# A change to a kernel

A Trainium2 kernel in Tile for eight cores. Each change is traced through the code before it is run; then its result is given, and at the end why.

## The inputs

From the reference program:

~~~python
D_MODEL = 2048
BATCH = 1
SEQ = 256
DEPTH = 2
HEAD_DIM = 128
N_HEADS_TOTAL = D_MODEL // HEAD_DIM
N_HEADS_C = N_HEADS_TOTAL // 4
N_HEADS_A = (N_HEADS_TOTAL - N_HEADS_C) // 2
N_HEADS_B = N_HEADS_TOTAL - N_HEADS_C - N_HEADS_A
DIFF_QK_DIM = HEAD_DIM // 2
WIDTH_A = N_HEADS_A * HEAD_DIM
WIDTH_B = N_HEADS_B * HEAD_DIM
WIDTH_C = N_HEADS_C * HEAD_DIM
MIX_WIDTH = WIDTH_A + WIDTH_B + WIDTH_C
IN_COLS = 3 * WIDTH_A + 3 * WIDTH_B + 2 * WIDTH_C
DILATION_PATTERNS = ((128, 1), (512, 4), (2048, 16))
BLK = 128
CHUNK = 128
ROPE_THETA = 500000.0
ROPE_FRACTION = 4
FFN_DIM = 5632
CONV_WIDTH = 3
EPS = 1e-6
kernel_name = "hybrid_dilated_diff_sgu_convffn"
_first_inputs = setup_float32
_narrow_inputs = setup_float32
~~~

The reference program's inputs, by name, type and shape, before any split over the cores:

~~~text
x: bfloat16 [1, 256, 2048]
norm_mix: bfloat16 [2, 2048]
w_in: bfloat16 [2, 2048, 5632]
lambda_q1: bfloat16 [2, 64]
lambda_k1: bfloat16 [2, 64]
lambda_q2: bfloat16 [2, 64]
lambda_k2: bfloat16 [2, 64]
diff_subln: bfloat16 [2, 128]
sgu_ln_g: bfloat16 [2, 512]
sgu_ln_b: bfloat16 [2, 512]
sgu_w: bfloat16 [2, 4, 128, 128]
sgu_b: bfloat16 [2, 4, 128]
w_out: bfloat16 [2, 2048, 2048]
norm_ffn: bfloat16 [2, 2048]
w_up: bfloat16 [2, 2048, 11264]
conv_w: bfloat16 [2, 3, 11264]
conv_b: bfloat16 [2, 11264]
w_down: bfloat16 [2, 5632, 2048]
norm_final: bfloat16 [2048]
~~~

## The kernel

This version passes the check below. Parts that the changes do not touch are left out, as marked.

~~~python
import math
import numpy as np
import concourse.bass as bass
from concourse import mybir
ALU = mybir.AluOpType
AF = mybir.ActivationFunctionType
AX = mybir.AxisListType
BF = mybir.dt.bfloat16
F32 = mybir.dt.float32
P = 128
NC = 8
D = 2048
S = 256
KT = D // P
# ... lines 15 to 27 left out
def _tables():
    def rope(head_dim):
        rd = head_dim // 4
        inv = 1.0 / (500000.0 ** (np.arange(0, rd, 2, dtype=np.float64) / rd))
        ang = np.arange(S, dtype=np.float64)[:, None] * inv[None, :]
        return np.cos(ang).T, np.sin(ang).T
# ... lines 34 to 56 left out
    mask = -np.concatenate([full[:, :P, :P], full[:, P:, :]], axis=2)
# ... lines 58 to 73 left out
    mf = np.concatenate([mask[kinds], flags], axis=2)
    return trig.astype(np.float32), mf.astype(np.float32)
def kernel(tc, ins, outs):
    import ml_dtypes
    nc = tc.nc
    V, A, G, T, SY = nc.vector, nc.scalar, nc.gpsimd, nc.tensor, nc.sync
# ... lines 80 to 87 left out
    with (
        tc.tile_pool(name="wts", bufs=1) as wts,
        tc.tile_pool(name="cst", bufs=1) as cst,
        tc.tile_pool(name="net", bufs=1) as net,
        tc.tile_pool(name="act", bufs=2) as act,
        tc.tile_pool(name="pacc", bufs=3, space=bass.MemoryType.PSUM) as pacc,
        tc.tile_pool(name="psc", bufs=1, space=bass.MemoryType.PSUM) as psc,
        tc.tile_pool(name="pmi", bufs=3, space=bass.MemoryType.PSUM) as pmi,
    ):
        xtt = wts.tile([P, 2, D], BF, tag="wup", name="xtt")
        xt = [xtt[:, h] for h in range(2)]
        identt = cst.tile([P, P], BF, name="ident")
        A.dma_start(out=identt[:], in_=d_eye[:, :])
        ident = identt[:]
        g0r = cst.tile([16, P], BF, name="g0r")
        A.dma_start(out=g0r[:], in_=ins["norm_mix"][0].rearrange("(k p) -> k p", p=P))
# ... lines 104 to 106 left out
        for i, n in enumerate(("lambda_q1", "lambda_k1", "lambda_q2", "lambda_k2")):
            A.dma_start(out=lamr[:, i], in_=ins[n][:, :])
        A.dma_start(out=rows1[0:2, :], in_=ins["diff_subln"][:, :])
        ctab = cst.tile([P, 2 * S + 2 * P], BF, name="ctab")
        trig, tri = ctab, ctab[:, 2 * S + P : 2 * S + 2 * P]
        mflag = cst.tile([P, 3 * P + 8], F32, name="mflag")
        mask, flag = mflag[:, 0 : 3 * P], mflag[:, 3 * P :]
# ... lines 114 to 126 left out
        w_out, w_up, w_dn = [None] * 2, [None] * 2, [None] * 2
        qoff = ps_ * 256 + (ps_ // 3) * 1536
        koff = qoff + 768 - (ps_ // 6) * 768
        voff = qoff + 1536 - (ps_ // 6) * 1024
        why = "the core index is in range(8)"
        qoff, koff, voff = (
# ... lines 133 to 138 stand in the diff
                    d.ins, o.ins.name,
                    mybir.DependencyInfo(mybir.DependencyClass.Sync, mybir.DependencyReason.DATA),
                    reason="bound the bulk loads in flight",
# ... lines 142 to 148 stand in the diff
                after(d, gate)
            bulk.append(d)
        def load_in(l, gate=None):
            for j, off in ((2, voff), (0, qoff), (1, koff)):
                t = wts.tile([P, KT, 256], BF, name=f"win{j}")
                src = ins["w_in"][l].rearrange("(k p) c -> p k c", p=P)
# ... lines 155 to 218 left out
                G.dma_start(out=rows[CV + 86 : CV + 88, 64 * g : 64 * g + 64], in_=ins["conv_b"][:, bass.ds(o + 640, 64)])
            G.dma_start(out=rows[92:94, :], in_=ins["norm_mix"][1][bass.ds(pg_ * 256, 256)].rearrange("(m p) -> m p", p=P))
            G.dma_start(out=rows[94:96, :], in_=ins["norm_final"][:].rearrange("(m p) -> m p", p=P))
        def ccol(l, j, t):
            if t == 5:
                return CV + (80 + l * 3 + j if j < 3 else 86 + l)
# ... lines 225 to 230 stand in the diff
            load_up(0, g)
        ones = cst.tile([P, P], F32, name="ones")
        V.memset(ones[:], 1.0)
        onesb = cst.tile([P, P], BF, name="onesb")
        V.memset(onesb[:], 1.0)
# ... lines 236 to 243 left out
        mixall = [[net.tile([P, NC, 2, P], BF, name=f"mx{h}") for h in range(2)]] * 2
# ... lines 245 to 252 left out
        ):
            nsem = [0]
            def gather(dst, src):
                s = cc.sems[nsem[0]]
                nsem[0] += 1
                pat = "R p f -> S p R f" if len(src.shape) == 2 else "R p a f -> S p R a f"
                inc = cc.remote_dma_broadcast_einops(dst, src, remote_sem=s, repeat=pat)
                cc.wait_inc(s, inc, acquire=[dst])
            def rscatter(dst, src):
                s = cc.sems[nsem[0]]
                nsem[0] += 1
                inc = cc.remote_dma_broadcast_einops(dst, src, remote_sem=s, rearrange="R p S f -> S p R f")
# ... lines 265 to 269 left out
            def start_x(h):
                A.activation(rsi[0][h][:].rearrange("p c f -> p (c f)"), xt[h], AF.Square, scale=D**-0.5, accum_out=ssq0[h][:])
                for c in range(4):
                    tp = pmi.tile([P, 4, P], BF, name="mi")
                    for i in range(4):
                        k = c * 4 + i
                        T.transpose(tp[:, i], xt[h][:, k * P : (k + 1) * P], ident)
                    V.tensor_tensor(out=gx0[h][:, c * 4 : c * 4 + 4], in0=tp[:], in1=g0[:, c * 4 : c * 4 + 4].unsqueeze(2).broadcast_to([P, 4, P]), op=ALU.mult)
            def own_x():
                for h in range(2):
                    tp = pmi.tile([P, 2, P], BF, name="mi")
                    for i in range(2):
                        T.transpose(tp[:, i], xo[:, h, i * P : (i + 1) * P], ident)
                    V.tensor_copy(out=xs[h][:], in_=tp[:])
# ... lines 284 to 289 left out
            def setup_cols():
                cp = pmi.tile([P, P], BF, name="mi")
                T.transpose(cp[:], rows[:], ident)
# ... lines 293 to 295 left out
            ls = cst.tile([2, 2], F32, name="ls")
            le = cst.tile([2, 2], F32, name="le")
            def setup_lam1():
                lp = cst.tile([2, 2, 64], F32, name="lp")
                V.tensor_tensor(out=lp[:], in0=lamr[:, 0::2], in1=lamr[:, 1::2], op=ALU.mult)
                V.tensor_reduce(out=ls[:], in_=lp[:], axis=AX.X, op=ALU.add)
            def setup_geff():
                for l in range(2):
                    V.tensor_scalar(out=geff[:, l : l + 1], in0=cols1[:, l : 1 + l], scalar1=1.0 - lam_init[l], scalar2=flag[:, 2:3], op0=ALU.mult, op1=ALU.mult)
                V.tensor_scalar(out=geff[:], in0=geff[:], scalar1=flag[:, 3:4], scalar2=flag[:, 5:6], op0=ALU.add, op1=ALU.mult)
            def setup_lam2():
                ld = cst.tile([2, 2], F32, name="ld")
                V.tensor_tensor(out=ld[:, 0:1], in0=le[:, 1:2], in1=le[:, 0:1], op=ALU.subtract)
                dd = cst.tile([2, 2], F32, name="dd")
                V.tensor_scalar(out=dd[:], in0=ident[0:2, 0:2], scalar1=ld[:, 0:1], scalar2=None, op0=ALU.mult)
                lq = pmi.tile([P, 2], F32, name="mi")
                T.matmul(lq[:], ones[0:2, :], dd[:], start=True, stop=True)
                for l in range(2):
                    V.tensor_scalar(out=nlam[:, l : l + 1], in0=lq[:, l : l + 1], scalar1=-lam_init[l], scalar2=flag[:, 2:3], op0=ALU.add, op1=ALU.mult)
            def setup_rows1():
                cp = pmi.tile([P, 32], BF, name="mi")
                T.transpose(cp[:], rows1[:], ident[0:32, 0:32])
                V.tensor_copy(out=cols1[:], in_=cp[:])
            def setup_sgu1(l):
                wp_ = pmi.tile([P, 2, P], BF, name="mi")
                for s in range(2):
                    T.transpose(wp_[:, s], sgw[:, l, s], ident)
                V.tensor_tensor(out=wmT[l][:], in0=wp_[:], in1=tri.unsqueeze(1).broadcast_to([P, 2, P]), op=ALU.mult)
            def setup_sgu2(l):
                ra = pmi.tile([P, 2, 2, P], F32, name="mi")
# ... lines 326 to 337 stand in the diff
                A.activation(junk[:], ones[:, 0:1], fn)
            def rsqrt(out, x, eps):
                if eps is not None:
                    G.tensor_scalar(out=out, in0=x, scalar1=eps, scalar2=None, op0=ALU.add)
                    x = out
# ... lines 343 to 354 left out
            def diag(r):
                dg = act.tile([P, P], F32, name="dg")
                V.tensor_scalar(out=dg[:], in0=ident, scalar1=r[:], scalar2=None, op0=ALU.mult)
                return dg
            def bcast(dg):
                pr = pmi.tile([P, P], F32, name="mi")
                T.matmul(pr[:], ones[:], dg[:], start=True, stop=True)
                R = act.tile([P, P], F32, name="R", bufs=4)
                V.tensor_copy(out=R[:], in_=pr[:])
                return R
            def rstd_from(sqt):
                tot = act.tile([P, 1], F32, name="tot")
                V.tensor_reduce(out=tot[:], in_=sqt.rearrange("p r o -> p o r"), axis=AX.X, op=ALU.add)
                return rstd_of(tot[:], None)
            kT = [cst.tile([P, 2, S], BF, name="kT")] * 2
            vS = [cst.tile([P, 2, 256], BF, name="vS")] * 2
            ub = [cst.tile([P, 11, S + 2], BF, name=f"ub{l}") for l in range(1)] * 2
# ... lines 372 to 375 left out
            def sumsq(x2):
                pq = pmi.tile([P, 1], F32, name="mi")
                for m in range(2):
                    T.matmul(pq[:], x2[:, m], onesb[:, 0:1], start=(m == 0), stop=(m == 1))
# ... lines 380 to 385 left out
            def send_x(h, gcol, dst, dsq):
# ... lines 387 to 389 left out
                A.activation(x2[:], xs[h][:], AF.Square)
                return x2, dsq
            def send_sq(x2, dsq):
                pq = sumsq(x2)
                sqs = act.tile([P, 1], F32, name="sqs")
                V.tensor_scalar(out=sqs[:], in0=pq[:], scalar1=1.0 / D, scalar2=EPS / NC, op0=ALU.mult, op1=ALU.add)
                gather(dsq[:], sqs[:])
            def xk(l, j, h, k):
                return gx[l][j][h][:, k // 2, k % 2]
            class Mixer:
# ... lines 400 to 403 left out
                def pre(m):
                    l, h = m.l, m.h
                    m.r = rstd_of(ssq0[h][:]) if l == 0 else rstd_from(sq[l][0][h][:])
                def pre1(m):
                    m.dgr = diag(m.r)
                def pre2(m):
                    h = m.h
                    m.R = bcast(m.dgr)
                    m.cr = act.tile([P, 2, P], BF, name="cr")
                    V.tensor_tensor(out=m.cr[:, 0], in0=trig[:, h * P : (h + 1) * P], in1=m.R[:], op=ALU.mult)
                    V.tensor_tensor(out=m.cr[:, 1], in0=trig[:, S + h * P : S + (h + 1) * P], in1=m.R[:], op=ALU.mult)
                def pv_(m, k0=0, k1=KT):
                    if k0 == 0:
                        m.vac = pacc.tile([P, 256], F32, name="acc")
                    for k in range(k0, k1):
                        T.matmul(m.vac[:], xk(m.l, 0, m.h, k), w_in[m.l][2][:, k, :], start=(k == 0), stop=(k == KT - 1))
                def ev(m):
                    m.gv = act.tile([P, 256], F32, name="gv")
                    st = act.tile([P, 2], F32, name="stl")
                    m.gate_v = A.activation(m.gv[:], m.vac[:], AF.Gelu, scale=m.r[:], accum_out=st[:, 0:1])
                    gj = act.tile([P, 256], BF, name="gj")
                    A.activation(gj[:], m.gv[:], AF.Square, scale=512.0**-0.5, accum_out=st[:, 1:2])
                    gather(stat[m.l][m.h][:], st[:])
                def vs(m, eng=None):
                    if eng is None:
                        A.activation(vS[m.l][:, m.h], m.vac[:], AF.Copy, scale=m.r[:])
                    else:
                        V.tensor_scalar(out=vS[m.l][:, m.h], in0=m.vac[:], scalar1=m.r[:], scalar2=None, op0=ALU.mult)
                def pq_(m, c0=0, c1=4, k0=0, k1=KT):
                    for c in range(c0, c1):
                        if c % 2 == 0 and k0 == 0:
                            m.qk[c // 2] = pacc.tile([P, 2, P], F32, name="acc")
                        for k in range(k0, k1):
                            T.matmul(m.qk[c // 2][:, c % 2], w_in[m.l][c // 2][:, k, (c % 2) * P : (c % 2 + 1) * P], xk(m.l, 0, m.h, k), start=(k == 0), stop=(k == KT - 1))
# ... lines 438 to 440 left out
                def gelu_u(m):
                    m.gu = act.tile([P, 2, P], BF, name="gu")
                    A.activation(m.gu[:], m.uR[:], AF.Gelu, scale=flag[:, 4:5])
                def raw(m, part):
                    m.rw = m.__dict__.get("rw", {})
                    m.rw[part] = act.tile([P, 2, P], BF, name="raw", bufs=3)
                    m.gate = A.activation(m.rw[part][:], m.qk[part][:], AF.Copy)
                def rope(m, part):
                    m.rope_a(part)
                    m.rope_b(part)
                def rope_a(m, part):
                    l, raw = m.l, m.rw[part]
                    rot = pmi.tile([P, 2, P], F32, name="mi")
                    T.matmul(rot[:], trig[:, 2 * S : 2 * S + P], raw[:], start=True, stop=True)
                    t1 = act.tile([P, 2, P], BF, name="t1")
                    V.tensor_tensor(out=t1[:], in0=raw[:], in1=m.cr[:, 0:1].broadcast_to([P, 2, P]), op=ALU.mult)
                    t2 = act.tile([P, 2, P], BF, name="t2")
                    V.tensor_tensor(out=t2[:], in0=rot[:], in1=m.cr[:, 1:2].broadcast_to([P, 2, P]), op=ALU.mult)
                    m.t12 = t1, t2
                def rope_b(m, part):
                    l = m.l
                    t1, t2 = m.t12
                    if part == 1:
                        V.tensor_tensor(out=kT[l][:, :, m.hs], in0=t1[:], in1=t2[:], op=ALU.add)
                        return
                    qr = act.tile([P, 2, P], BF, name="qr")
                    V.tensor_tensor(out=qr[:], in0=t1[:], in1=t2[:], op=ALU.add)
                    m.qm = act.tile([P, 2, 2, P], BF, name="qm")
# ... lines 469 to 495 stand in the diff
                    tp = pmi.tile([P, 2, 2, P], F32, name="mi")
                    pT = act.tile([P, 2, 2, P], BF, name="pT")
                    m.pT = pT
                    for s in range(2):
                        V.reciprocal(out=rl[:, 2 * s : 2 * s + 2], in_=m.sl[:, 2 * s : 2 * s + 2])
                        A.activation(m.dg[:, 2 * s], ident, AF.Copy, scale=rl[:, 2 * s : 2 * s + 1])
                        V.tensor_scalar(out=m.dg[:, 2 * s + 1], in0=ident, scalar1=rl[:, 2 * s + 1 : 2 * s + 2], scalar2=nlam[:, l : l + 1], op0=ALU.mult, op1=ALU.mult)
                        for kb in range(h + 1):
                            for j in range(2):
                                T.matmul(tp[:, s, kb], m.E[:, s, j, kb * P : (kb + 1) * P], m.dg[:, 2 * s + j], start=(j == 0), stop=(j == 1))
                    m.tp = tp
                def tr2(m):
# ... lines 508 to 511 left out
                    else:
                        A.activation(pT[:, 1, 0 : h + 1], tp[:, 1, 0 : h + 1], AF.Copy)
                def pv1(m, dve=False):
                    h, l = m.h, m.l
                    o = pmi.tile([P, 2, P], F32, name="mi")
                    for s in range(2):
                        for kb in range(h + 1):
                            T.matmul(o[:, s], m.pT[:, s, kb], vS[l][:, kb, s * P : (s + 1) * P], start=(kb == 0), stop=(kb == h))
                    os_ = act.tile([P, 2], F32, name="os")
                    oj = act.tile([P, 2, P], BF, name="oj")
                    for s in range(2):
                        if dve:
# ... lines 524 to 527 left out
                            V.tensor_tensor_reduce(
                                out=oj[:, s], in0=o[:, s], in1=o[:, s], scale=1.0, scalar=0.0,
                                op0=ALU.mult, op1=ALU.add, accum_out=os_[:, s : s + 1],
                            )
                        else:
                            A.activation(oj[:, s], o[:, s], AF.Square, accum_out=os_[:, s : s + 1])
# ... lines 534 to 536 left out
                def pv2(m):
                    o, orr = m.o, m.orr
                    V.tensor_scalar(out=orr[:], in0=orr[:], scalar1=flag[:, 6:7], scalar2=flag[:, 3:4], op0=ALU.mult, op1=ALU.add)
                    m.on = act.tile([P, 2, P], BF, name="on")
                    V.tensor_scalar(out=m.on[:, 0], in0=o[:, 0], scalar1=orr[:, 0:1], scalar2=None, op0=ALU.mult)
                    V.tensor_scalar(out=m.on[:, 1], in0=o[:, 1], scalar1=orr[:, 1:2], scalar2=None, op0=ALU.mult)
                def ln1(m):
                    l, h = m.l, m.h
                    st = stat[l][h]
                    ms = act.tile([P, 4], F32, name="ms")
                    V.tensor_tensor(out=ms[:, 0:2], in0=st[:, 6], in1=st[:, 7], op=ALU.add)
                    V.tensor_scalar(out=ms[:, 2:3], in0=ms[:, 0:1], scalar1=-1.0 / 512, scalar2=None, op0=ALU.mult)
                    V.scalar_tensor_tensor(out=ms[:, 3:4], in0=ms[:, 2:3], scalar=ms[:, 2:3], in1=ms[:, 1:2], op0=ALU.mult, op1=ALU.subtract)
                    V.tensor_scalar(out=ms[:, 3:4], in0=ms[:, 3:4], scalar1=-1.0, scalar2=0.0, op0=ALU.mult, op1=ALU.max)
                    vr = act.tile([P, 1], F32, name="vr")
                    rsqrt(vr[:], ms[:, 3:4], EPS)
                    m.ms, m.vr = ms, vr
                def ln2(m):
                    ms, vr = m.ms, m.vr
                    m.vh = act.tile([P, 256], BF, name="vh")
                    V.tensor_scalar(out=m.vh[:], in0=m.gv[:], scalar1=ms[:, 2:3], scalar2=vr[:], op0=ALU.add, op1=ALU.mult)
                def y(m):
                    l = m.l
                    yp = pmi.tile([P, 2, P], F32, name="mi")
                    for s in range(2):
                        T.matmul(yp[:, s], m.vh[:, s * P : (s + 1) * P], wmT[l][:, s], start=True, stop=True)
                    m.yp = yp
                def yc_(m):
                    m.yc_a()
                    m.yc_b()
                def yc_a(m):
                    l, yp = m.l, m.yp
                    m.yc = act.tile([P, 2, P], F32, name="yc")
                    for s in range(2):
                        V.scalar_tensor_tensor(out=m.yc[:, s], in0=yp[:, s], scalar=cols1[:, 2 + 2 * l + s : 3 + 2 * l + s], in1=BT[l][:, s], op0=ALU.mult, op1=ALU.add)
# ... lines 572 to 580 stand in the diff
            def outproj(l, h):
                acc = pacc.tile([P, 2, P], F32, name="acc")
                for m in range(2):
                    for k in range(KT):
                        T.matmul(acc[:, m], w_out[l][:, k, m * P : (m + 1) * P], mixall[l][h][:, k // 2, k % 2], start=(k == 0), stop=(k == KT - 1))
                return acc
            def outsend(l, h, acc):
                V.tensor_tensor(out=xs[h][:], in0=xs[h][:], in1=acc[:], op=ALU.add)
                return send_x(h, 88 + 2 * l, gx[l][1][h], sq[l][1][h])
            PAIRS = [(0, 6), (1, 7), (2, 8), (3, 9), (4, 10), (5,)]
            class Ffn:
                def __init__(m, l, h):
                    m.l, m.h, m.acc, m.c, m.m1 = l, h, {}, {}, {}
                def pre(m):
                    m.r = rstd_from(sq[m.l][1][m.h][:])
                    m.gate0 = m.r.made
                def pre1(m):
                    m.dgr = diag(m.r)
                def pre2(m):
                    m.R = bcast(m.dgr)
                def mm(m, p, i0=0, i1=2):
                    l, h = m.l, m.h
                    if i0 == 0:
                        m.acc[p] = pacc.tile([P, 2, P], F32, name="acc")
                    acc = m.acc[p]
                    for i, t in list(enumerate(PAIRS[p]))[i0:i1]:
                        o = t * P if t < 6 else 768 + (t - 6) * P
                        for k in range(KT):
                            T.matmul(acc[:, i], w_up[l][:, k, o : o + P], xk(l, 1, h, k), start=(k == 0), stop=(k == KT - 1))
                def ev1(m, p):
                    l, h = m.l, m.h
                    u, R, lo, pr, acc = ub[l], m.R, h * P, PAIRS[p], m.acc[p]
# ... lines 613 to 616 left out
                    V.tensor_tensor(out=ut[:, :, 2 + lo : 2 + lo + P], in0=acc[:, 0:n], in1=R[:].unsqueeze(1).broadcast_to([P, n, P]), op=ALU.mult)
                    for i, t in enumerate(pr):
                        w = lambda j: cols[:, ccol(l, j, t) : ccol(l, j, t) + 1]
                        A.activation(c[:, i], u[:, t, lo + 2 : lo + 2 + P], AF.Identity, bias=w(3), scale=w(2))
                        A.activation(m1[:, i], u[:, t, lo + 1 : lo + 1 + P], AF.Copy, scale=w(1))
                    m.m1[p] = m1
                def ev1b(m, p):
                    l, h = m.l, m.h
                    u, lo, pr, c, m1 = ub[l], h * P, PAIRS[p], m.c[p], m.m1[p]
                    n = len(pr)
                    for i, t in enumerate(pr):
                        w = lambda j: cols[:, ccol(l, j, t) : ccol(l, j, t) + 1]
                        V.scalar_tensor_tensor(out=c[:, i], in0=u[:, t, lo : lo + P], scalar=w(0), in1=c[:, i], op0=ALU.mult, op1=ALU.add)
                    V.tensor_tensor(out=c[:, 0:n], in0=c[:, 0:n], in1=m1[:, 0:n], op=ALU.add)
                    m.gate = A.activation(c[:, 2], c[:, 0], AF.Tanh, scale=0.5)
                def ev2(m, p):
                    h, c = m.h, m.c[p]
                    V.scalar_tensor_tensor(out=c[:, 2], in0=c[:, 2], scalar=1.0, in1=c[:, 0], op0=ALU.add, op1=ALU.mult)
                    if p < 5:
# ... lines 636 to 642 stand in the diff
                        if q in (1, 2):
                            accs[q] = psc.tile([P, 2, S], F32, name=f"sc{q - 1}")[:].rearrange("p a (b f) -> p (a b) f", b=2)
                        else:
                            accs[q] = pacc.tile([P, 4, P], F32, name="acc")[:]
                    for i in range(4):
                        ct = q * 4 + i
                        for k in ks:
                            T.matmul(accs[q][:, i], wdn[:, k, ct * P : (ct + 1) * P], hb[h][:, k], start=(i == 0 and k == 0), stop=(i == 3 and k == 5))
                def evac(q):
                    if q % 2 == 0:
                        A.activation(rsi[l][h][:, q * 4 : q * 4 + 4], accs[q], AF.Copy)
                    else:
# ... lines 655 to 660 stand in the diff
                    filler()
                for q in range(3):
                    mms(q, (4, 5))
                    evac(q)
                if filler2 is not None:
                    filler2()
# ... lines 667 to 669 left out
            def sum_send(l, h):
                sm = pacc.tile([P, 2, P], F32, name="acc")
                for r in range(NC):
                    T.matmul(sm[:].rearrange("p m f -> p (m f)"), ident, rso[l][h][:, r].rearrange("p m f -> p (m f)"), start=(r == 0), stop=(r == NC - 1))
                V.tensor_tensor(out=xs[h][:], in0=xs[h][:], in1=sm[:], op=ALU.add)
                return send_x(h, 92, gx[1][0][h], sq[1][0][h])
# ... lines 676 to 681 left out
            def fin_xs(h, ms):
                sm = pacc.tile([P, len(ms), P], F32, name="acc")
                for i, m in enumerate(ms):
                    T.matmul(sm[:, i], xs[h][:, m], identF[:], start=(i == 0), stop=False)
                return sm
            fin_part = act.tile([P, 2], F32, name="fpart")
            def fin_send(h, ms, sm, last):
                n = len(ms)
                for r in range(NC):
                    for i, m in enumerate(ms):
                        blk = rso[1][h][:, r, m] if h == 0 else rso[1][h][:].rearrange("p r m f -> p (r m) f")[:, m * NC + r]
                        T.matmul(sm[:, i], blk, ident, start=False, stop=(r == NC - 1 and i == n - 1))
                smf = sm[:].rearrange("p m f -> p (m f)")
# ... lines 695 to 697 left out
                A.activation(jk[:, 0:n].rearrange("p m f -> p (m f)"), smf, AF.Square, scale=D**-0.5, accum_out=part)
                V.tensor_tensor(out=fs[:, 0 : 64 * n].bitcast(BF), in0=smf, in1=grow[:, ms[0] * P : (ms[0] + n) * P], op=ALU.mult)
                if last:
                    if n == 2:
                        V.tensor_scalar(out=fs[:, 64 * n : 64 * n + 1], in0=part, scalar1=EPS / NC, scalar2=None, op0=ALU.add)
                    else:
                        V.tensor_scalar(out=fs[:, 64 * n : 64 * n + 1], in0=part, scalar1=fin_part[:, 0:1], scalar2=EPS / NC, op0=ALU.add, op1=ALU.add)
                gather(fin_view(h, ms[0]).bitcast(F32), fs[:, 0 : 64 * n + (1 if last else 0)])
            def final_out(h):
# ... lines 707 to 715 left out
                for c, eng in ((0, SY), (1, A)):
# ... lines 717 to 720 left out
            def down_last(filler):
                h, l, accs = 1, 1, {}
                cts = [[0, 2, 4, 6], [8, 10, 12, 14], [1, 3, 5, 7], [9, 11, 13, 15]]
                def mms(q, ks):
                    if q not in accs:
                        if q in (1, 2):
                            accs[q] = psc.tile([P, 2, S], F32, name=f"sc{q - 1}")[:].rearrange("p a (b f) -> p (a b) f", b=2)
                        else:
                            accs[q] = pacc.tile([P, 4, P], F32, name="acc")[:]
                    for i, ct in enumerate(cts[q]):
                        for k in ks:
                            T.matmul(accs[q][:, i], wdn[:, k, ct * P : (ct + 1) * P], hb[h][:, k], start=(i == 0 and k == 0), stop=(i == 3 and k == 5))
# ... lines 733 to 739 left out
                filler()
# ... lines 741 to 743 left out
                A.activation(rsi[l][h][:, 0:4], accs[0], AF.Copy)
# ... lines 745 to 748 left out
                A.activation(rsi[l][h][:, 8:12], accs[2], AF.Copy)
                mms(3, range(6))
                V.tensor_copy(out=rsi[l][h][:, 12:14], in_=accs[3][:, 0:2])
                A.activation(rsi[l][h][:, 14:16], accs[3][:, 2:4], AF.Copy)
                half(1)
            a, b = Mixer(0, 0), Mixer(0, 1)
# ... lines 755 to 767 stand in the diff
                    b.pre()
                    a.ev()
                    a.vs()
                    b.pre1()
                    b.pv_()
                    a.pre2()
                    b.ev()
                    b.vs()
                    load_rows()
                    a.pq_(0, 1)
                    b.pre2()
                    a.pq_(1, 2)
                    a.raw(0)
                    a.eu()
                    a.gelu_u()
                    b.pq_(0, 1)
                    a.rope(0)
                    b.pq_(1, 2)
# ... lines 786 to 828 stand in the diff
                    o0 = outproj(0, 0)
# ... lines 830 to 840 stand in the diff
                    f0.pre1()
                    f0.mm(1, 0, 1)
# ... lines 843 to 914 stand in the diff
                f0.ev2(1)
# ... lines 916 to 921 stand in the diff
                f0.ev1b(3)
                f0.ev2(2)
                f0.mm(5)
                f0.ev1(5)
# ... lines 926 to 946 stand in the diff
                f1.mm(3)
                f1.ev1(3)
                f1.ev1b(2)
                if l == 0:
                    load_up(1, 1)
                f1.mm(4)
                f1.ev1(4)
                f1.ev1b(3)
                if l == 0:
                    q0 = sum_send(l, 0)
                f1.ev2(2)
                f1.mm(5)
# ... lines 959 to 966 stand in the diff
                if l == 0:
# ... lines 968 to 993 stand in the diff
                        fin_send(0, (0, 1), sm, True)
                    down_last(fin0)
                    sa = fin_xs(1, (0,))
                    sb = fin_xs(1, (1,))
                    final_out(0)
# ... lines 999 to 1001 left out
~~~

## The check

Each version is built for the chip and then run in the instruction-level simulator with its race detector on. The run must end, and the outputs must be finite and agree with the reference within bounds. A version can fail by a data race, a semaphore race, a deadlock, NaN or inf, wrong values, a read of memory that it has not written, or a refusal by the build. The simulator fills memory that was never written with NaN and refuses most reads of bytes that still belong to an earlier tile. Tile gives a tile its slot at its first write; tiles of one tag take their slots in the order in which the code first writes them, while other ready work may be reordered; a deadlock over slots is found when the kernel is built.

## Change 1, to the kernel above

~~~diff
--- before.py
+++ after.py
@@ -133,6 +133,7 @@
             nc.s_assert_within(SY.snap(v), 0, 5632 - 256, skip_runtime_bounds_check_because=why) for v in (qoff, koff, voff)
         )
         bulk = []
+        inflight = [4]
         def after(d, *others):
             for o in others:
                 tc.add_manual_dep(
@@ -142,7 +143,7 @@
                 )
         def pull(out, in_, gate=None):
             d = SY.dma_start(out=out, in_=in_)
-            lag = 4 if len(bulk) < 16 else 3
+            lag = inflight[0]
             if len(bulk) >= lag:
                 after(d, bulk[-lag])
             if gate is not None:
@@ -225,6 +226,7 @@
             g, t = (0, t) if t < 5 else (1, t - 6)
             return CV + 40 * g + ((l * 3 + j) * 5 + t if j < 3 else 30 + l * 5 + t)
         load_xo()
+        inflight[0] = 3
         load_out(0)
         load_sgw(1)
         for g in range(3):
@@ -326,12 +328,12 @@
                 T.matmul(ra[:, 0], onesb[:], wmT[l][:], start=True, stop=True)
                 T.matmul(ra[:, 1], onesb[0:1, :], sgb[:, l], start=True, stop=True)
                 rb = cst.tile([P, 2, P], F32, name="rb")
-                A.activation(rb[:], ra[:, 1], AF.Copy)
+                V.tensor_copy(out=rb[:], in_=ra[:, 1])
                 for s in range(2):
                     V.scalar_tensor_tensor(out=BT[l][:, s], in0=ra[:, 0, s], scalar=cols1[:, 6 + 2 * l + s : 7 + 2 * l + s], in1=rb[:, s], op0=ALU.mult, op1=ALU.add)
             junk = cst.tile([P, 1], F32, name="junk")
             def spin(n, which=1):
-                t = psc.tile([P, 2, S], F32, name=f"sc{which}")
+                t = pacc.tile([P, 2, S], F32, name="acc") if which == 2 else psc.tile([P, 2, S], F32, name=f"sc{which}")
                 for _ in range(n):
                     T.matmul(t[:, 0, 0:P], onesb[:], ident, start=True, stop=True)
             def warm(fn):
@@ -469,27 +471,32 @@
                     V.tensor_scalar(out=m.qm[:, 0], in0=qr[:], scalar1=flag[:, 0:1], scalar2=None, op0=ALU.mult)
                     V.tensor_scalar(out=m.qm[:, 1], in0=qr[:], scalar1=flag[:, 1:2], scalar2=None, op0=ALU.mult)
                 def sc(m):
+                    m.sc_mm()
+                    m.sc_t(0)
+                    m.sc_t(1)
+                def sc_mm(m):
                     nk, l = m.nk, m.l
-                    mk = mask[:, 0:P] if m.h == 0 else mask[:, P:]
-                    mx = act.tile([P, 4], F32, name="mx")
+                    m.mx = act.tile([P, 4], F32, name="mx")
                     m.E = act.tile([P, 2, 2, S], BF, name="E", bufs=1)
                     m.sl = act.tile([P, 4], F32, name="sl")
                     m.dg = act.tile([P, 4, P], BF, name="pdg")
-                    scs = []
+                    m.scs = []
                     for s in range(2):
                         sc = psc.tile([P, 2, S], F32, name=f"sc{s}")
                         for j in range(2):
                             T.matmul(sc[:, j, 0:nk], m.qm[:, j, s], kT[l][:, s, 0:nk], start=True, stop=True)
-                        scs.append(sc)
-                    for s in range(2):
-                        sm = act.tile([P, 2, S], F32, name="sm")
-                        for j in range(2):
-                            i = 2 * s + j
-                            m.gate_sc = V.tensor_tensor_reduce(
-                                out=sm[:, j, 0:nk], in0=scs[s][:, j, 0:nk], in1=mk, scale=1.0, scalar=3.0e38,
-                                op0=ALU.add, op1=ALU.min, accum_out=mx[:, i : i + 1],
-                            )
-                            A.activation(m.E[:, s, j, 0:nk], sm[:, j, 0:nk], AF.Exp, scale=-1.0, bias=mx[:, i : i + 1], accum_out=m.sl[:, i : i + 1])
+                        m.scs.append(sc)
+                def sc_t(m, s):
+                    nk = m.nk
+                    mk = mask[:, 0:P] if m.h == 0 else mask[:, P:]
+                    sm = act.tile([P, 2, S], F32, name="sm")
+                    for j in range(2):
+                        i = 2 * s + j
+                        V.tensor_tensor_reduce(
+                            out=sm[:, j, 0:nk], in0=m.scs[s][:, j, 0:nk], in1=mk, scale=1.0, scalar=3.0e38,
+                            op0=ALU.add, op1=ALU.min, accum_out=m.mx[:, i : i + 1],
+                        )
+                        A.activation(m.E[:, s, j, 0:nk], sm[:, j, 0:nk], AF.Exp, scale=-1.0, bias=m.mx[:, i : i + 1], accum_out=m.sl[:, i : i + 1])
                 def tr(m):
                     h, l = m.h, m.l
                     rl = act.tile([P, 4], F32, name="rl")
@@ -572,9 +579,14 @@
                 def yc_b(m):
                     V.tensor_tensor(out=m.yc[:], in0=m.yc[:], in1=m.gu[:], op=ALU.mult)
                 def join(m):
-                    op_ = pmi.tile([P, 2, P], BF, name="mi")
+                    m.join_t()
+                    m.join_s()
+                def join_t(m):
+                    m.op_ = pmi.tile([P, 2, P], BF, name="mi")
                     for s in range(2):
-                        T.transpose(op_[:, s], m.on[:, s], ident)
+                        T.transpose(m.op_[:, s], m.on[:, s], ident)
+                def join_s(m):
+                    op_ = m.op_
                     mx_ = act.tile([P, 2, P], BF, name="mix")
                     V.scalar_tensor_tensor(out=mx_[:], in0=op_[:], scalar=geff[:, m.l : m.l + 1], in1=m.yc[:], op0=ALU.mult, op1=ALU.add)
                     gather(mixall[m.l][m.h][:], mx_[:])
@@ -636,7 +648,7 @@
                         V.tensor_tensor(out=hb[h][:, p], in0=c[:, 2], in1=c[:, 1], op=ALU.mult)
                     else:
                         V.tensor_tensor(out=hb[h][0:64, 5], in0=c[0:64, 2], in1=c[64:128, 0], op=ALU.mult)
-            def down(l, h, filler=None, filler2=None):
+            def down(l, h, filler=None, filler2=None, filler0=None):
                 accs = {}
                 def mms(q, ks):
                     if q not in accs:
@@ -655,6 +667,8 @@
                         V.tensor_copy(out=rsi[l][h][:, q * 4 : q * 4 + 4], in_=accs[q])
                 for q in range(3):
                     mms(q, range(3))
+                if filler0 is not None:
+                    filler0()
                 for q in range(3):
                     mms(q, (3,))
                 if filler is not None:
@@ -755,13 +769,16 @@
             for l in range(2):
                 f0, f1 = Ffn(l, 0), Ffn(l, 1)
                 if l == 0:
-                    warm(AF.Gelu)
+                    warm(AF.Exp)
                     g0p = pmi.tile([P, 16], BF, name="mi")
                     T.transpose(g0p[:], g0r[:], ident[0:16, 0:16])
                     V.tensor_copy(out=g0[:], in_=g0p[:])
+                    setup_lam1()
+                    A.activation(le[:], ls[:], AF.Exp)
+                    warm(AF.Gelu)
                     start_x(0)
                     a.pre()
-                    setup_lam1()
+                    setup_lam2()
                     a.pre1()
                     a.pv_()
                     start_x(1)
@@ -786,43 +803,47 @@
                     b.raw(0)
                     b.eu()
                     b.gelu_u()
+                    setup_rows1()
+                    setup_sgu1(0)
+                    warm(AF.Exp)
                     a.pq_(2, 3)
-                    b.rope(0)
+                    setup_sgu2(0)
+                    setup_geff()
                     a.ln1()
                     a.pq_(3, 4)
                     a.raw(1)
-                    A.activation(le[:], ls[:], AF.Exp)
-                    setup_rows1()
-                    setup_sgu1(0)
-                    b.ln1()
-                    setup_geff()
                     a.rope(1)
                     b.pq_(2, 3)
                     a.sc()
-                    setup_sgu2(0)
-                    setup_lam2()
+                    b.rope_a(0)
                     a.ln2()
                     b.pq_(3, 4)
+                    b.rope_b(0)
                     a.y()
                     a.tr()
                     b.raw(1)
                     a.tr2()
+                    b.rope_a(1)
                     a.pv1()
-                    b.rope_a(1)
                     b.rope_b(1)
                     a.yc_()
-                    spin(8)
+                    spin(4)
+                    b.sc_mm()
+                    b.ln1()
+                    a.pv2()
+                    spin(6, 2)
+                    a.join_t()
+                    b.sc_t(0)
+                    a.join_s()
+                    b.sc_t(1)
+                    own_x()
                     b.ln2()
-                    a.pv2()
-                    a.join()
-                    b.sc()
-                    own_x()
                     b.y()
                     setup_cols()
                     G.memset(wdn[64:128, 5, :], 0.0)
                     A.activation(identF[:], ident, AF.Copy)
-                    spin(30)
                     b.yc_()
+                    spin(10)
                     b.tr()
                     warm(AF.Tanh)
                     b.tr2()
@@ -830,11 +851,11 @@
                     q0 = outsend(0, 0, o0)
                     b.pv1()
                     send_sq(*q0)
-                    spin(20)
+                    spin(16)
                     b.pv2()
                     b.join()
                     setup_sgu1(1)
-                    spin(10)
+                    spin(6)
                     f0.mm(0)
                     f0.pre()
                     load_dn(l, gate=f0.gate0)
@@ -843,72 +864,77 @@
                     f0.pre2()
                     f0.mm(1, 1, 2)
                     setup_sgu2(1)
+                    f0.ev1(0)
+                    f0.mm(2)
+                    f0.ev1(1)
+                    f0.ev1b(0)
                 else:
                     b = Mixer(1, 1)
-                    spin(4)
                     a.rope(1)
                     spin(6)
                     a.sc()
+                    a.ln1()
+                    b.pv_(0, 6)
                     a.ln2()
-                    b.pv_(0, 4)
-                    a.y()
-                    b.pv_(4, 10)
                     a.tr()
-                    a.yc_a()
-                    b.pv_(10, 13)
+                    b.pv_(6, 10)
                     a.tr2()
                     a.pv1()
-                    b.pre()
-                    a.yc_b()
-                    b.pre1()
-                    b.pv_(13, 16)
-                    b.pre2()
+                    a.y()
+                    a.yc_()
+                    b.pv_(10, 16)
                     b.pq_(0, 1)
                     a.pv2()
+                    a.join()
+                    b.pre()
+                    b.pre1()
+                    b.pq_(1, 2, 0, 8)
+                    b.pre2()
                     b.ev()
-                    a.join()
-                    b.pq_(1, 2)
+                    b.pq_(1, 2, 8, 16)
                     b.raw(0)
                     b.eu()
                     b.gelu_u()
+                    warm(AF.Exp)
                     b.pq_(2, 3)
                     b.rope(0)
+                    b.vs(V)
                     o0 = outproj(1, 0)
                     q0 = outsend(1, 0, o0)
                     b.pq_(3, 4)
                     b.raw(1)
-                    warm(AF.Exp)
                     send_sq(*q0)
                     b.rope(1)
-                    b.vs(V)
+                    b.ln1()
                     spin(6)
                     b.sc()
-                    b.ln1()
+                    b.ln2()
+                    b.y()
                     f0.mm(0)
-                    b.ln2()
+                    b.yc_()
+                    f0.mm(1, 0, 1)
                     b.tr()
                     f0.pre()
                     load_dn(l, gate=f0.gate0)
                     b.tr2()
-                    f0.mm(1, 0, 1)
-                    b.y()
+                    f0.mm(1, 1, 2)
+                    f0.pre1()
                     b.pv1()
-                    f0.pre1()
-                    b.yc_()
-                    f0.mm(1, 1, 2)
                     f0.pre2()
+                    f0.ev1(0)
+                    f0.mm(2)
                     b.pv2()
                     b.join()
-                f0.ev1(0)
-                f0.mm(2)
-                f0.ev1(1)
-                f0.ev1b(0)
+                    f0.ev1(1)
+                    f0.ev1b(0)
+                    f0.mm(3)
                 o1 = outproj(l, 1)
                 q1 = outsend(l, 1, o1)
                 f0.ev1b(1)
                 f0.ev2(0)
                 f0.ev1(2)
-                f0.mm(3)
+                if l == 0:
+                    f0.mm(3)
                 fold_up(l)
                 f0.ev1(3)
                 f0.ev1b(2)
@@ -916,6 +942,7 @@
                 f0.mm(4)
                 send_sq(*q1)
                 if l == 0:
+                    inflight[0] = 2
                     load_in(1)
                     load_out(1)
                 f0.ev1(4)
@@ -926,21 +953,22 @@
                 f0.ev1b(4)
                 f0.ev2(3)
                 f1.mm(0)
-                f1.pre()
                 f0.ev1b(5)
                 f0.ev2(4)
+                f1.pre()
+                f0.ev2(5)
                 f1.pre1()
-                f0.ev2(5)
                 f1.mm(1)
-                f1.pre2()
                 if l == 0:
                     load_up(1, 0)
-                f1.ev1(0)
-                f1.ev1(1)
-                f1.ev1b(0)
-                f1.ev1b(1)
-                f1.ev2(0)
-                down(l, 0)
+                def fill0():
+                    f1.pre2()
+                    f1.ev1(0)
+                    f1.ev1(1)
+                    f1.ev1b(0)
+                    f1.ev1b(1)
+                    f1.ev2(0)
+                down(l, 0, filler0=fill0)
                 f1.mm(2)
                 f1.ev1(2)
                 f1.ev2(1)
@@ -959,8 +987,6 @@
                 f1.ev1(5)
                 f1.ev1b(4)
                 f1.ev2(3)
-                if l == 0:
-                    send_sq(*q0)
                 f1.ev1b(5)
                 f1.ev2(4)
                 f1.ev2(5)
@@ -968,26 +994,28 @@
                     load_up(1, 2)
                     a = Mixer(1, 0)
                     def fill():
-                        a.pv_()
+                        warm(AF.Gelu)
+                        a.pv_(0, 4)
+                    def fill2():
                         a.pre()
                         a.pre1()
-                        warm(AF.Gelu)
-                    down(l, 1, filler=fill, filler2=a.pre2)
-                    a.pq_(0, 1)
+                    down(l, 1, filler0=lambda: send_sq(*q0), filler=fill, filler2=fill2)
+                    a.pv_(4, 16)
+                    a.pre2()
                     a.ev()
                     a.vs()
+                    a.pq_(0, 1)
                     a.pq_(1, 2)
                     a.raw(0)
                     a.eu()
                     a.gelu_u()
                     warm(AF.Exp)
+                    q1 = sum_send(l, 1)
                     a.pq_(2, 3)
                     a.rope(0)
-                    q1 = sum_send(l, 1)
+                    send_sq(*q1)
                     a.pq_(3, 4)
                     a.raw(1)
-                    send_sq(*q1)
-                    a.ln1()
                 else:
                     def fin0():
                         sm = fin_xs(0, (0, 1))
~~~

### Trace

**Step 1. Hunks in order.**
- `inflight = [4]`; `pull` takes `lag = inflight[0]`. The value becomes 3 after `load_xo()` and 2 before `load_in(1)`. This alters sync edges between bulk DMAs on the SY queue.
- `setup_sgu2`: the copy of `ra[:, 1]` to `rb` moves from A to V.
- `spin(n, 2)` uses a `pacc` tile of tag `acc` instead of `sc1`.
- `sc` splits into `sc_mm` and `sc_t(s)`; `m.mx` and `m.scs` are new names, and `m.gate_sc` disappears.
- `join` splits into `join_t` and `join_s`, with `m.op_` between them.
- `down` gains `filler0`.
- Layer 0 mixer: lambda setup moves first, `setup_rows1`/`setup_sgu1(0)`/`setup_sgu2(0)` come earlier, and the b half is reordered.
- Layer 1 mixer: reordered, with `f0.ev1(0)` and `f0.mm(2)`, `f0.mm(3)` earlier.
- FFN: `f1.pre2` to `f1.ev2(0)` move into `fill0` inside `down(l, 0)`; `send_sq(*q0)` moves into `down(0, 1)`; `a.pv_` is split 0..4 and 4..16 around its tail.

**Step 2. DMA lag.** Can the new edge form a cycle? `after(d, bulk[-lag])` runs before `bulk.append(d)`. With lag 2 and 20 entries, DMA 20 waits on entry 18. With lag 4 and 3 entries, nothing is added. Every edge points to a DMA issued earlier on the same queue. A tile slot that `load_in(1)` needs has its readers, the `pv_` or `pq_` calls of layer 0, earlier in the code, and `load_out(1)` follows `outproj(0, 1)`. Neither the lag nor the slots point forward.

**Step 3. `setup_sgu2` on V.** `rb` is F32 in SBUF and `ra[:, 1]` is F32 in PSUM; V may read PSUM. The following `scalar_tensor_tensor` has one PSUM tensor, `ra[:, 0, s]`, with `rb` in SBUF, so the one-PSUM-input limit holds. The second matmul's `start=True` clears flags in the bank, but the Trainium skill's PSUM page states that it clears bits, not data, so the finished `ra[:, 0]` stays. Its scalar `cols1[:, 6 + ...]` is written by `setup_rows1()`, now two calls earlier, and `wmT[0]` by `setup_sgu1(0)`. In order.

**Step 4. Lambda setup moved to the front.** `setup_lam1` reads `lamr`, filled by four A DMAs. `ls` feeds `A.activation(le[:], ls[:], AF.Exp)`, and `setup_lam2` then reads `le`. `ones` is memset above, and `ident` is loaded above. It also reads `flag[:, 2:3]`, earlier than before. The load of `mflag` is in left-out lines, so whether it stands before this read is not shown; `mflag` is declared beside `ctab`, well ahead of the loop. Nothing printed writes it late: the printed part of `load_rows` fills `rows`.

**Step 5. `sc` split in layer 0.** Does anything reuse `sc0`/`sc1` between `b.sc_mm()` and `b.sc_t(1)`? The calls between are `b.ln1`, `a.pv2`, `spin(6, 2)`, `a.join_t`, `b.sc_t(0)`, `a.join_s`. A default spin there would want `sc1`, whose release comes from the later `b.sc_t(1)`; `spin(6, 2)` takes `acc` instead. That tile is [P, 2, 256] F32, 2048 bytes, one bank. Its `acc` predecessors are `a.vac`, `b.vac`, `a.qk[0]`, `b.qk[0]`, `a.qk[1]`, `b.qk[1]`; the last two are read by `a.raw(1)` and `b.raw(1)`, both earlier, so slots are free. `spin(4)` precedes `b.sc_mm`, and `spin(10)` follows `b.sc_t(1)`.

`E` has one buffer. b's first write to it is the Exp in `b.sc_t(0)`, after `a.tr()`, whose matmuls are the last readers of a's `E`. `kT` for b needs both `rope_b(1)` calls, and both precede `b.sc_mm`. `m.mx` columns are written by the reduce just before each Exp reads them.

**Step 6. `pmi`, three slots.** Layer 0: `a.y` yp, `a.tr` tp, `b.rope_a(1)` rot, `a.pv1` o. When o is first written, tp has been read by `a.tr2` and rot by `rope_a`, with only yp still live. `a.yc_` frees yp, and `a.pv2` frees o. Then `join_t` holds `op_` while `sc_t(0)` takes no `mi`; `join_s` reads it. `own_x` takes two afterwards. In layer 1 the order is tp, o, yp, op_, pr; never more than o and yp at once among these. It fits.

**Step 7. Other rotating tags.** `raw` has 3 buffers: `a.raw(0)` is consumed by `a.rope(0)` before `b.raw(1)`, the fourth. `t1`/`t2`: `rope_b(0)` of b is written before `rope_a(1)` overwrites `m.t12`. `qm` of b is made at `b.rope_b(0)`, after `a.sc()`. These hold.

**Step 8. Layer 1 `acc` tiles.** `b.pv_(0, 6)` allocates `vac`; the pieces 6..10 and 10..16 continue it with start only at k = 0 and stop at k = 15. `b.pq_(0, 1)` allocates `qk[0]`. `b.pq_(1, 2, 0, 8)` has c = 1, so no allocation; k 0..7, then 8..15 finish the column. Its `start` at k = 0 clears the bank after column 0 has finished, so no partial sum is lost. `b.pre()` sets `m.r` before `b.ev`. `b.raw(0)` and `b.eu` come before `qk[1]` and `o0`, and `b.vs(V)` frees `vac` before `outproj(1, 0)`.

Then `mm(0)`, `mm(1)`, `ev1(0)`, `mm(2)`, `ev1(1)`, `mm(3)`, `outproj(1, 1)`: `mm(3)` takes what `ev1(0)` frees, and `o1` what `ev1(1)` frees. The conditional `if l == 0: f0.mm(3)` keeps exactly one `mm(3)` per layer, before `f0.ev1(3)`. No forward wait.

**Step 9. `down` with fillers.** At `down(l, 0)`, `f1.mm(0)` and `f1.mm(1)` hold two `acc` slots and `accs[0]` the third; q = 1, 2 use `sc0`, `sc1`. All f0 accs were read by `f0.ev1(5)`. `fill0` then runs `pre2`, `ev1(0)`, `ev1(1)`, releasing two before q = 3 wants one. `f1.pre1` set `m.dgr` earlier. The first `mms` reads `hb[0]` k 0..2, written by `f0.ev2(0..2)`.

`down(0, 1)`: `accs[0]`, `vac` and `accs[3]` make three. `vac` stays open to `a.pv_(4, 16)` in its own bank, and its release waits on nothing after it but `a.ev` and `a.vs`.

**Step 10. Cross-core sends.** `send_sq(*q0)` is in `filler0`, and `q0` is not rebound until layer 1, so the lambda sees the right pair. It gathers `sq[1][0][0]` before `a.pre()` in `fill2` reads it. Every gather still occurs once, so `cc.sems[nsem[0]]` gets the same count with one semaphore per call, in the same order on all cores. `mixall` is shared by both layers; a layer 1 `a.join` on any core follows a gather of every core's `sum_send(0, 0)`, itself after each core's `outproj(0, 0)`. The same chain through `sum_send(0, 1)` covers half 1.

**Step 11. Removed name.** `m.gate_sc` has no printed reader; the printed gate is `f0.gate0`. Left-out lines cannot be checked.

**Step 12. Weighing.** No printed line gives a fault. The riskiest access is `b.sc_mm` holding both `psc` banks across a spin, closed by `pacc.tile([P, 2, S], F32, name="acc") if which == 2`. The remainder is the unseen `mflag` load and bodies. The forecast is a pass.

Verdict before the run: it passes the check (chance of passing: 83 in 100).

### Result

The version passed the check.

## Why change 1 passed

A near version deadlocked:

~~~text
concourse.bass_interp.DeadlockException: Deadlock detected!
Tile sc1_699 (needed by I-700, InstMatmult from kernel.py::338) is waiting for a slot of tag 'sc1' (without tag= or offset=, a tile's tag is its name) of pool 'psc' (bufs=1); all of that tag's slots are held by sc1_684.
If the tiles on a line above must be live at the same time, raise bufs= for their tag or give some of them another tag.
Core 0, ins I-701, InstMatmult from kernel.py::338 deadlocked waiting for instruction I-700, InstMatmult from kernel.py::338 to start in instruction I-701
[cut]
~~~

From that version to this one:

~~~diff
--- before.py
+++ after.py
@@ -334,5 +334,5 @@
             junk = cst.tile([P, 1], F32, name="junk")
             def spin(n, which=1):
-                t = psc.tile([P, 2, S], F32, name=f"sc{which}")
+                t = pacc.tile([P, 2, S], F32, name="acc") if which == 2 else psc.tile([P, 2, S], F32, name=f"sc{which}")
                 for _ in range(n):
                     T.matmul(t[:, 0, 0:P], onesb[:], ident, start=True, stop=True)
@@ -832,5 +832,5 @@
                     b.ln1()
                     a.pv2()
-                    spin(6)
+                    spin(6, 2)
                     a.join_t()
                     b.sc_t(0)
~~~

The easiest place to break was layer 0, between `b.sc_mm()` and `b.sc_t(1)`. `sc_mm` fills `sc0` and `sc1`, pool `psc` has `bufs=1`, and `sc1` is last read by the reduce in `b.sc_t(1)`. A spin stands in between. Here it is `spin(6, 2)`, which takes `pacc.tile([P, 2, S], F32, name="acc")`: 2048 bytes, a tag with three slots whose earlier holders were read before it. The nearest default spins stand clear: `spin(4)` before `b.sc_mm()`, `spin(10)` after `b.sc_t(1)`.

The near version had `spin(6)`, hence tag `sc1`. Its message says `sc1_699`, needed by `I-700`, waits while `sc1_684` holds the only slot; that holder is likely b's score tile. `I-701`, from the same matmul line, waits behind `I-700`.

The rest of the cycle is cut from the message. The likely ring is this: the spin stands before `a.join_t()` on the tensor engine, `a.join_s()` needs those transposes, and `b.sc_t(1)`, which would free the slot, follows `a.join_s()` on the vector engine.

The deciding rule comes from the code's `bufs=1` and from the message: a tile's first write needs a free slot of its tag.

On a chip. No chip run of this version is shown, and a pass in the simulator leaves that open.

The trace in hindsight. The forecast was right, and step 5 decided it: a default spin "would want `sc1`, whose release comes from the later `b.sc_t(1)`". It did not follow the ring through `join_t` and `join_s`. Step 3 is false in "now two calls earlier": `setup_rows1()` stands four calls before `setup_sgu2(0)`, with `setup_sgu1(0)`, `warm(AF.Exp)` and `a.pq_(2, 3)` between. The order it concludes still holds. Step 1 is false in saying that `spin(n, 2)` takes `acc` "instead of `sc1`": the old line would have named that tile `sc2`, and `sc1` is the tag of a default spin.

Step 4 rested on the left-out load of `mflag`, and step 11 on left-out readers of `m.gate_sc`; step 10's `send_x` body is partly left out. The pass settles these for the simulated run, together with the slot counts of steps 6, 8 and 9.

To carry over. When a routine is split so that PSUM tiles of a one-slot tag stay unread across other calls, check every call placed in the gap, warm-up matmuls included, for a first write to that same tag.
